# Attention score scheduling: the sample items' score matmuls issued four at a time, two items to each PSUM bank

A Trainium2 kernel in raw Bass, reviewed for correctness before it was run.

## The reference

~~~python
import math, functools
import jax, jax.numpy as jnp
from jax import lax
import numpy as np
D_MODEL = 1024
BATCH = 1
SEQ = 512
DEPTH = 1
DEC_BATCH = 1
DEC_SEQ = 256
PAST_LEN = 128
D_MIX = D_MODEL
D_ATT = D_MIX // 2
D_CONV = D_MIX - D_ATT
ATT_HEAD_DIM = 64
N_ATT_HEADS = D_ATT // (2 * ATT_HEAD_DIM)
N_MAPS = 2 * N_ATT_HEADS
V_HEAD_DIM = 2 * ATT_HEAD_DIM
CONV_WIDTH = 3
D_IN = 3 * D_ATT + 3 * D_CONV
Q_BLOCK = 128
NUM_BUCKETS = 32
MAX_DISTANCE = 128
N_GROUPS = 4
EXPERTS_PER_GROUP = 4
N_EXPERTS = N_GROUPS * EXPERTS_PER_GROUP
TOP_K_IN_GROUP = 2
D_EXPERT = 256
PLE_DIM = 256
EPS = 1e-6
kernel_name = "hymba_diffattn_shortconv_hmoe_encoder"
def rmsnorm(x, g):
    xf = x.astype(jnp.float32)
    y = xf * lax.rsqrt(jnp.mean(xf * xf, axis=-1, keepdims=True) + EPS)
    return (y * g.astype(jnp.float32)).astype(x.dtype)
def t5_bucket(rel):
    half = NUM_BUCKETS // 2
    max_exact = half // 2
    ret = (rel > 0).astype(jnp.int32) * half
    n = jnp.abs(rel)
    nf = jnp.maximum(n, 1).astype(jnp.float32)
    large = max_exact + (jnp.log(nf / max_exact) / math.log(MAX_DISTANCE / max_exact)
                         * (half - max_exact)).astype(jnp.int32)
    large = jnp.minimum(large, half - 1)
    return ret + jnp.where(n < max_exact, n, large)
def diff_attention(q, k, v, lam, rel_bias):
    B, _, S, d = q.shape
    nb = S // Q_BLOCK
    scale = 1.0 / math.sqrt(ATT_HEAD_DIM)
    q_blocks = q.reshape(B, N_MAPS, nb, Q_BLOCK, d).transpose(2, 0, 1, 3, 4)
    starts = jnp.arange(nb, dtype=jnp.int32) * Q_BLOCK
    k_pos = jnp.arange(S, dtype=jnp.int32)
    def one_block(args):
        qb, start = args
        q_pos = start + jnp.arange(Q_BLOCK, dtype=jnp.int32)
        bucket = t5_bucket(k_pos[None, :] - q_pos[:, None])
        bias = rel_bias[bucket].astype(jnp.float32).transpose(2, 0, 1)
        s = jnp.einsum('bhqd,bhkd->bhqk', qb, k).astype(jnp.float32) * scale + bias[None]
        p = jax.nn.softmax(s, axis=-1).reshape(B, N_ATT_HEADS, 2, Q_BLOCK, S)
        a = (p[:, :, 0] - lam * p[:, :, 1]).astype(v.dtype)
        return jnp.einsum('bhqk,bhkv->bhqv', a, v)
    o = lax.map(one_block, (q_blocks, starts))
    return o.transpose(1, 0, 3, 2, 4).reshape(B, S, N_ATT_HEADS, V_HEAD_DIM)
def short_conv3(h, w):
    hp = jnp.pad(h, ((0, 0), (1, 1), (0, 0)))
    return w[0] * hp[:, :-2] + w[1] * hp[:, 1:-1] + w[2] * hp[:, 2:]
def hier_moe(h, w_group, b_group, w_erouter, b_erouter, w_gate_up, w_down):
    B, S, D = h.shape
    t = h.reshape(B * S, D)
    g_logits = (t @ w_group + b_group).astype(jnp.float32)
    p_group = jax.nn.softmax(g_logits, axis=-1)
    g_idx = jnp.argmax(p_group, axis=-1)
    g_w = jnp.max(p_group, axis=-1)
    e_logits = (t @ w_erouter + b_erouter).astype(jnp.float32).reshape(-1, N_GROUPS, EXPERTS_PER_GROUP)
    e_sel = jnp.take_along_axis(e_logits, g_idx[:, None, None], axis=1)[:, 0]
    p_exp = jax.nn.softmax(e_sel, axis=-1)
    top_v, top_i = lax.top_k(p_exp, TOP_K_IN_GROUP)
    top_v = top_v / jnp.sum(top_v, axis=-1, keepdims=True)
    expert_id = g_idx[:, None] * EXPERTS_PER_GROUP + top_i
    combine = jnp.sum(jax.nn.one_hot(expert_id, N_EXPERTS, dtype=jnp.float32)
                      * (g_w[:, None] * top_v)[..., None], axis=1).astype(h.dtype)
    out = jnp.zeros_like(t)
    for e in range(N_EXPERTS):
        gu = t @ w_gate_up[e]
        y = (jax.nn.silu(gu[:, :D_EXPERT]) * gu[:, D_EXPERT:]) @ w_down[e]
        out = out + combine[:, e:e + 1] * y
    return out.reshape(B, S, D)
def encode(x, p, norm_mix, w_in, q_norm, k_norm, lambda_q1, lambda_k1, lambda_q2, lambda_k2,
           attn_sub_norm, conv_w, w_out, rel_bias, norm_ffn, w_group, b_group, w_erouter, b_erouter,
           w_gate_up, w_down, w_ple_proj, w_ple_gate, ple_norm):
    B, S, _ = x.shape
    for i in range(DEPTH):
        h = rmsnorm(x, norm_mix[i])
        z = h @ w_in[i]
        q, k, v, b_g, c_g, xc = jnp.split(
            z, [D_ATT, 2 * D_ATT, 3 * D_ATT, 3 * D_ATT + D_CONV, 3 * D_ATT + 2 * D_CONV], axis=-1)
        q = rmsnorm(q.reshape(B, S, N_MAPS, ATT_HEAD_DIM), q_norm[i]).transpose(0, 2, 1, 3)
        k = rmsnorm(k.reshape(B, S, N_MAPS, ATT_HEAD_DIM), k_norm[i]).transpose(0, 2, 1, 3)
        v = v.reshape(B, S, N_ATT_HEADS, V_HEAD_DIM).transpose(0, 2, 1, 3)
        lambda_init = 0.8 - 0.6 * math.exp(-0.3 * i)
        lam = (jnp.exp(jnp.sum(lambda_q1[i].astype(jnp.float32) * lambda_k1[i].astype(jnp.float32)))
               - jnp.exp(jnp.sum(lambda_q2[i].astype(jnp.float32) * lambda_k2[i].astype(jnp.float32)))
               + lambda_init)
        o_att = diff_attention(q, k, v, lam, rel_bias)
        o_att = (rmsnorm(o_att, attn_sub_norm[i]) * (1.0 - lambda_init)).reshape(B, S, D_ATT)
        o_conv = b_g * short_conv3(c_g * xc, conv_w[i])
        x = x + jnp.concatenate([o_att, o_conv], axis=-1) @ w_out[i]
        h = rmsnorm(x, norm_ffn[i])
        x = x + hier_moe(h, w_group[i], b_group[i], w_erouter[i], b_erouter[i], w_gate_up[i], w_down[i])
        e = rmsnorm(p[i] @ w_ple_proj[i], ple_norm[i])
        x = x + jax.nn.sigmoid(x @ w_ple_gate[i]) * e
    return x
def setup_inputs(seed: int = 0) -> dict:
    key = jax.random.key(seed)
    ks = jax.random.split(key, 26)
    f32 = jnp.float32
    nrm = lambda k, shape, s: jax.random.normal(k, shape, f32) * s
    gain = lambda k, shape: 1.0 + 0.02 * jax.random.normal(k, shape, f32)
    return {
        "x_prompt": nrm(ks[0], (BATCH, SEQ, D_MODEL), 1.0),
        "x_sample": nrm(ks[1], (DEC_BATCH, DEC_SEQ, D_MODEL), 1.0),
        "p_prompt": nrm(ks[2], (DEPTH, BATCH, SEQ, PLE_DIM), 1.0),
        "p_sample": nrm(ks[3], (DEPTH, DEC_BATCH, DEC_SEQ, PLE_DIM), 1.0),
        "norm_mix": gain(ks[4], (DEPTH, D_MODEL)),
        "w_in": nrm(ks[5], (DEPTH, D_MODEL, D_IN), D_MODEL ** -0.5),
        "q_norm": gain(ks[6], (DEPTH, ATT_HEAD_DIM)),
        "k_norm": gain(ks[7], (DEPTH, ATT_HEAD_DIM)),
        "lambda_q1": nrm(ks[8], (DEPTH, ATT_HEAD_DIM), 0.1),
        "lambda_k1": nrm(ks[9], (DEPTH, ATT_HEAD_DIM), 0.1),
        "lambda_q2": nrm(ks[10], (DEPTH, ATT_HEAD_DIM), 0.1),
        "lambda_k2": nrm(ks[11], (DEPTH, ATT_HEAD_DIM), 0.1),
        "attn_sub_norm": gain(ks[12], (DEPTH, V_HEAD_DIM)),
        "conv_w": nrm(ks[13], (DEPTH, CONV_WIDTH, D_CONV), CONV_WIDTH ** -0.5),
        "w_out": nrm(ks[14], (DEPTH, D_MIX, D_MODEL), D_MIX ** -0.5),
        "rel_bias": nrm(ks[15], (NUM_BUCKETS, N_MAPS), 0.1),
        "norm_ffn": gain(ks[16], (DEPTH, D_MODEL)),
        "w_group": nrm(ks[17], (DEPTH, D_MODEL, N_GROUPS), D_MODEL ** -0.5),
        "b_group": nrm(ks[18], (DEPTH, N_GROUPS), 0.01),
        "w_erouter": nrm(ks[19], (DEPTH, D_MODEL, N_EXPERTS), D_MODEL ** -0.5),
        "b_erouter": nrm(ks[20], (DEPTH, N_EXPERTS), 0.01),
        "w_gate_up": nrm(ks[21], (DEPTH, N_EXPERTS, D_MODEL, 2 * D_EXPERT), D_MODEL ** -0.5),
        "w_down": nrm(ks[22], (DEPTH, N_EXPERTS, D_EXPERT, D_MODEL), D_EXPERT ** -0.5),
        "w_ple_proj": nrm(ks[23], (DEPTH, PLE_DIM, D_MODEL), PLE_DIM ** -0.5),
        "w_ple_gate": nrm(ks[24], (DEPTH, D_MODEL, D_MODEL), D_MODEL ** -0.5),
        "ple_norm": gain(ks[25], (DEPTH, D_MODEL)),
    }
def reference(x_prompt, x_sample, p_prompt, p_sample, norm_mix, w_in, q_norm, k_norm,
              lambda_q1, lambda_k1, lambda_q2, lambda_k2, attn_sub_norm, conv_w, w_out, rel_bias,
              norm_ffn, w_group, b_group, w_erouter, b_erouter, w_gate_up, w_down,
              w_ple_proj, w_ple_gate, ple_norm):
    layer = functools.partial(
        encode, norm_mix=norm_mix, w_in=w_in, q_norm=q_norm, k_norm=k_norm,
        lambda_q1=lambda_q1, lambda_k1=lambda_k1, lambda_q2=lambda_q2, lambda_k2=lambda_k2,
        attn_sub_norm=attn_sub_norm, conv_w=conv_w, w_out=w_out, rel_bias=rel_bias,
        norm_ffn=norm_ffn, w_group=w_group, b_group=b_group, w_erouter=w_erouter,
        b_erouter=b_erouter, w_gate_up=w_gate_up, w_down=w_down,
        w_ple_proj=w_ple_proj, w_ple_gate=w_ple_gate, ple_norm=ple_norm)
    y_prompt = layer(x_prompt, p_prompt)
    y_sample = layer(x_sample, p_sample)
    return (y_prompt, y_sample)
_drawn_inputs = setup_inputs
def setup_inputs(seed=0):
    import zlib
    import numpy as np
    out = dict(_drawn_inputs(seed))
    spreads = {}
    factors = {'q_norm': 3.594,
     'k_norm': 2.901,
     'lambda_k1': 8.0,
     'lambda_q2': 8.0,
     'attn_sub_norm': 4.706,
     'norm_ffn': 2.847,
     'b_group': 6.245,
     'b_erouter': 5.25,
     'ple_norm': 7.369}
    for name, (base, spread) in spreads.items():
        noise = np.random.default_rng([zlib.crc32(name.encode()), seed]).standard_normal(out[name].shape)
        drawn = base * np.exp(spread * noise) if base else spread * noise
        out[name] = __import__('jax').numpy.asarray(drawn.astype(out[name].dtype))
    for name, factor in factors.items():
        out[name] = (out[name] * factor).astype(out[name].dtype)
    return out
~~~

## The kernel before

This version passed the check below.

Parts that the change does not touch are left out, as marked.

~~~python
from contextlib import ExitStack
import numpy as np
import concourse.bass as bass
from concourse import mybir
F32 = mybir.dt.float32
F32R = mybir.dt.float32r
F16 = mybir.dt.float16
I32 = mybir.dt.int32
U32 = mybir.dt.uint32
ALU = mybir.AluOpType
ACT = mybir.ActivationFunctionType
AX_X = mybir.AxisListType.X
P = 128
D = 1024
KD = D // P
SEQS = (512, 256)
TOK = sum(SEQS)
TILES = TOK // P
PROMPT_TILES = SEQS[0] // P
D_ATT = 512
HEADS = 4
MAPS = 2 * HEADS
HD = 64
VD = 128
BUCKETS = 32
MAX_DISTANCE = 128
G = 4
EPG = 4
E = G * EPG
DE = 256
PLE = 256
EPS = 1e-6
LAMBDA_INIT = 0.2
N = 512
ROUTES = G + E
PAIRS = 2 * TOK
OVER_TILES = PAIRS // (P + 1)
MOE_TILES = E + OVER_TILES
LOOP_TILE = E - 1
SKIP = 2048
LEVELS = TOK // P
COLS = 1 + LEVELS * E
MOE_ORDER = list(range(E))
CONV_B, X_B, GATE_B, Q_B, K_B, V_B = range(6)
IN_UNITS, OUT_UNITS, PLE_UNITS, MOE_UNITS, FIN_UNITS = 24, 8, 2, 6, 8
# ... lines 46 to 48 left out
WS = 8
RS = 6
GW = 896
REL = 1024
C_ID, C_DESC, C_D16, C_THR = 0, 128, 132, 148
C_T = C_THR + LEVELS + 1
C_ONE, C_SEQ = C_T + E, C_T + 2 * E
L_IOTA, L_TOK = 0, P
L_N = L_TOK + 2 * TILES
SETS = OVER_TILES + 2
C_N = C_SEQ + SETS
# ... lines 60 to 84 left out
RUNS = bucket_runs()
def build(nc, x, xT, pT, w_in, w_out, w_ple, w_moe, w_gate, w_route, gains, cols, rows, rel_bias,
          consts, counts, late, zeros, y_prompt, y_sample):
    bias_dram = nc.dram_tensor("bias_table", (MAPS, REL), F32, kind="Internal").ap()
    scale_dram = nc.dram_tensor("row_scale", (TILES, P), F32, kind="Internal").ap()
    bias_rows = nc.dram_tensor("bias_rows", (MAPS, P, REL), F32, kind="Internal").ap()
    h2_dram = nc.dram_tensor("h2_rows", (TOK, D), F32, kind="Internal").ap()
    x2_dram = nc.dram_tensor("x2_rows", (TOK, D), F32, kind="Internal").ap()
    y_dram = nc.dram_tensor("moe_rows", (PAIRS, D), F32, kind="Internal").ap()
    ctx = ExitStack()
    with ctx:
        base = 16512
        sizes = dict(W=WS * 8192, RAW=RS * 4096, A=49152, R1=12288, R2=12288, R3=12288, R4=12288,
                     TMP=8192, X=7168, S=9568)
# ... lines 99 to 105 left out
        def sm(name, n, dt=F32):
            t = sb(name, [P, n], dt, "S", small[0])
            small[0] += (4 * n + 31) // 32 * 32
            assert small[0] <= sizes["S"], small[0]
            return t
        W = sb("w_split", [P, WS, 2, 2, N], F32R, "W")
        RAW = sb("w_raw", [P, RS, 2, N], F32, "RAW")
        hTp = sb("h_T_prompt", [P, 2, KD, SEQS[0]], F32R, "A")
        hTs = sb("h_T_sample", [P, 2, KD, SEQS[1]], F32R, "A", 32768)
        xTr = [sb(f"x_T{j}", [P, 2, TOK], F32, r, o_) for j, (r, o_) in enumerate(
            (("R2", 0), ("R2", 6144), ("R4", 0), ("R4", 6144)))]
# ... lines 117 to 124 left out
        v = sb("v_tok", [P, TILES, N], F32, "R1")
        qT = [sb(f"q_T{i}", [P, HEADS, P], F32, "R3", 4096 * i) for i in range(TILES)]
        gcs = sb("conv_out", [P, TILES, 2, 4, P], F32, "R3")
        gc = [gcs[:, i, 1] for i in range(TILES)]
        rs = [sb("row_scale_prompt", [P, SEQS[0]], F32, "R4"),
              sb("row_scale_sample", [P, SEQS[1]], F32, "R4", 4096)]
        rs2 = [sb("row_scale2_prompt", [P, SEQS[0]], F32, "R4", 8192),
               sb("row_scale2_sample", [P, SEQS[1]], F32, "R4", 5120)]
        x2 = [sb(f"x2_{i}", [P, D], F32, "R3", 4096 * i) for i in range(TILES)]
        relb = sb("relb", [MAPS, BUCKETS], F32, "R3")
# ... lines 135 to 190 left out
        def rt(name, *shape, dt=F32):
            n = int(np.prod(shape))
            t = sb(name, [P, *shape], dt, "X", roff[0])
            roff[0] += ((2 if dt == F16 else 4) * n + 31) // 32 * 32
            assert roff[0] <= 6720
            return t
        r_ov = rt("r_ov", E, LEVELS - 1)
# ... lines 198 to 204 left out
        p_ge, p_hl = rt("pair_ge", 6, LEVELS + 1), rt("pair_hl", 6, LEVELS - 1)
        assert roff[0] <= 4864, roff[0]
        roff[0] = 6528
        r_ge = rt("r_ge", TILES, G)
# ... lines 209 to 216 left out
        def gt(name, *shape, dt=F32):
            n = int(np.prod(shape))
            t = sb(name, [P, *shape], dt, "S", small[0] + goff[0])
            goff[0] += ((2 if dt == F16 else 4) * n + 31) // 32 * 32
            assert goff[0] <= 4096
            return t
        cl = gt("late_sb", L_N)
# ... lines 224 to 258 left out
        bank = [ctx.enter_context(nc.psum_tensor(f"bank{i}", [P, N], F32)) for i in range(8)]
        def sem(name):
            return ctx.enter_context(nc.semaphore(name))
# ... lines 262 to 282 left out
        toep_ld = [sem(f"toep_loaded{i}") for i in range(HEADS)]
        pe_s, d_s, a_e, d_a = (sem(n) for n in (
            "pe_scores", "dve_scores", "act_exp", "dve_a"))
        pe_at, a_at, pe_o, a_o = (sem(n) for n in (
# ... lines 287 to 348 left out
        LAST = E - 1
        LATE = MOE_ORDER[LAST - 2]
        assert MOE_ORDER[LAST - 1] == LATE + 1
        PIECES = [((2 * (i % 2), 0, N), (2 * (i % 2) + 1, N, D)) for i in range(TILES - 1)] + [
            ((2, 0, N), (3, N, N + N // 2), (1, N + N // 2, D))]
        PICKS = (0, 1, 2, 0, 3, 4, 5)
        PICK_OF = (0, 1, 2, 4, 5, 6)
        CONSUMED = [(1, j) for j in range(4)] + [(2, j) for j in range(4)] + [(1, 4), (1, 5)]
# ... lines 357 to 359 left out
        STREAM = [u for u in CONSUMED if u[0] > 1] + [(LAST + 1, g) for g in range(FIN_UNITS)]
        AT = {u: k for k, u in enumerate(STREAM)}
        WSLOT = {(1, j): 2 + (j + 2) % 6 for j in range(6)}
# ... lines 363 to 406 left out
            nc.vector.wait_ge(hi_done, u + 1)
            nc.vector.tensor_tensor(W[:, u % WS, 1], raw(u)[0], f(W[:, u % WS, 0]),
                                    ALU.subtract).then_inc(lo_done, 1)
        def three(out, hi, lo, whi, wlo, first, last):
            nc.tensor.matmul(out, hi, whi, start=first, stop=False)
            nc.tensor.matmul(out, lo, whi, start=False, stop=False)
            return nc.tensor.matmul(out, hi, wlo, start=False, stop=last)
        def parts(i):
            return (hTp, i) if i < PROMPT_TILES else (hTs, i - PROMPT_TILES)
        def t_ready(eng, m):
            eng.wait_ge(t_free[m % 4], m // 4 + 1)
        TJ = {Q_B: 0, K_B: 6}
        def span(i):
            return ((slice(i, i + 1), slice(0, SEQS[0]), 0) if i < 4 else
                    (slice(2 * i - 8, 2 * i - 6), slice(SEQS[0], TOK), 1))
        def across(out, i, k, w, first, last):
            for c in range(*span(i)[0].indices(4)):
                if i < 4:
                    o_, xh, xl = out[:], hTp[:, 0, k], hTp[:, 1, k]
                else:
                    o_, xh, xl = (out[:, (c % 2) * SEQS[1]:(c % 2 + 1) * SEQS[1]], hTs[:, 0, k],
                                  hTs[:, 1, k])
                once = i < 4 or c % 2 == 0
                done = i < 4 or c % 2 == 1
                nc.tensor.matmul(o_, w[:, 0, k % 2, tk(c)], xh, start=first and once, stop=False)
                nc.tensor.matmul(o_, w[:, 0, k % 2, tk(c)], xl, start=False, stop=False)
                ins = nc.tensor.matmul(o_, w[:, 1, k % 2, tk(c)], xh, start=False, stop=last and done)
            return ins
        def keys(i):
            return (0, SEQS[0]) if i < PROMPT_TILES else (SEQS[0], SEQS[1])
        ITEMS = [(0, 0), (0, 1), (1, 0), (2, 0), (3, 0), (1, 1), (2, 1), (3, 1)] + [
            (h, i) for i in range(2, TILES) for h in range(HEADS)]
        NI = len(ITEMS)
        VP = PROMPT_TILES
        V_AT = {1 + j: j for j in range(4)}
        LATE_UNITS = {2 + j: OUT0 + 4 + j for j in range(4)}
        LAST_ITEM = [max(w for w in range(NI) if ITEMS[w][1] == i) for i in range(TILES)]
        O_AT = {LAST_ITEM[i] + 2: i for i in range(TILES)}
        CONV_AT = {**{5: (0, 0), 6: (0, 1)},
                   **{9 + 4 * i + half: (i + 1, half) for i in range(4) for half in range(2)}}
        ATT_AT = {7 + 4 * i + half: (i, half) for i in range(TILES - 1) for half in range(2)}
        STAT_AT = {9 + 4 * i: i for i in range(4)}
        H2_AT = {10 + 4 * i: i for i in range(4)}
        SPLIT_AT = {7 + 4 * i: i + 1 for i in range(5)}
        PLE_BANK = ((5, 6), (1, 2), (5, 6), (1, 2), (5, 6), (3, 5))
        ROUTE_AT = {13 + 4 * i: i for i in range(3)}
        TOP_AT = {14 + 4 * i + part: (i, part) for i in range(3) for part in range(3)}
        FIRST_HI = (0, 1, 3, 2)
        block = ctx.enter_context(nc.Block())
        @block.sync
        def _(sp):
            def unit(src, u):
                dst, loaded, _ = raw(u)
                if u >= RS:
                    sp.wait_ge(lo_done, u - RS + 1)
                sp.dma_start(dst, src).then_inc(loaded, 16)
            def x_row(i):
                if i >= 3:
                    sp.wait_ge(a_xq, i - 2)
                elif i == 2:
                    sp.wait_ge(a_xh, 4)
                sp.dma_start(xrow[i % 3][:], x[tk(i)]).then_inc(xrow_ld[i % 3], 16)
            def toeplitz(h):
                src = bass.AP(bias_rows.tensor, 2 * h * P * REL + P,
                              [[REL - 1, P], [P * REL, 2], [1, GW]])
                sp.dma_start(toep[h][:], src).then_inc(toep_ld[h], 16)
            sp.dma_start(xTr[0][:, 0], xT[0, :, 0]).then_inc(part_ld[0], 16)
# ... lines 474 to 481 left out
            for u in range(4, PLE0):
# ... lines 483 to 492 left out
                if u == 10:
                    sp.wait_ge(b_st, 32)
                    for q in range(2):
                        sp.dma_start(rs[q][:], bass.AP(scale_dram.tensor, q * SEQS[0], [[0, P], [1, SEQS[q]]])
                                     ).then_inc(rs_ld, 16)
                    sp.dma_start(bias_rows, bass.AP(bias_dram.tensor, 0, [[REL, MAPS], [0, P], [1, REL]])
# ... lines 499 to 544 left out
            for i in range(1, TILES):
                if i == TILES - 1:
                    sp.wait_ge(d_s, 2 * (NI - 1))
                    for j in (0, 1, 3):
                        first_unit(j)
                x_again(i)
                store_x2(i - 1)
                if i < TILES - 1:
# ... lines 553 to 555 left out
                    moe_unit((2, i - 1))
            sp.wait_ge(pe_o, NI)
            sp.dma_start(p_raw[:], pT).then_inc(p_ld, 16)
            for j in range(4, 6):
# ... lines 560 to 606 left out
            for u in STREAM:
                if (u[0] > 5 or u in ((5, 4), (5, 5))) and u[0] <= LAST:
                    moe_unit(u)
            for g in range(4):
# ... lines 611 to 644 left out
            for i in range(TILES):
# ... lines 646 to 648 left out
                if i == 0:
                    for j in range(4, TILES):
                        x2_again(j)
                dst = y_prompt[tk(i)] if i < PROMPT_TILES else y_sample[tk(i - PROMPT_TILES)]
                for q, (_, c0, c1) in enumerate(PIECES[i]):
                    sp.wait_ge(d_out, 2 * i + q + 1)
                    sp.dma_start(dst[:, c0:c1], outb[:, c0:c1]).then_inc(o_st[c0 // N], 16)
            sp.wait_ge(o_st[0], 16 * TILES)
            sp.wait_ge(o_st[1], 16 * (TILES + 1))
        @block.gpsimd
        def _(pool):
            pool.memset(mhalf[:], -0.5).then_inc(g_sum, 1)
            pool.wait_ge(g_sum, 1)
            pool.wait_ge(c_ld, 16 * 6)
            for k, c0, c1 in RUNS:
                pool.tensor_scalar(bias_sb[:, c0:c1], relb[:, k:k + 1].broadcast_to([MAPS, c1 - c0]),
                                   -1.0, None, ALU.mult).then_inc(g_sum, 1)
            steps = [1 + len(RUNS)]
# ... lines 667 to 678 left out
            def x2_std(i):
                ss = x2_ssq[:, i:i + 1]
                pool.wait_ge(a_x2, i + 1)
                inv_root(ss, 1, EPS).then_inc(g_x2, 1)
            for w in range(NI + 1):
                if w in O_AT:
                    o_std(O_AT[w])
# ... lines 686 to 688 left out
            x2_std(TILES - 2)
            pool.wait_ge(pe_o, NI)
            pool.memset(xg[0][:], 0.0).then_inc(gch, 1)
            pool.wait_ge(d_p, 1)
# ... lines 693 to 767 left out
        def _(act):
            act.dma_start(colv[:, 0:15 + 2 * KD], cols).then_inc(gain_ld, 16)
            def x_hi(k):
                if k == 1:
                    act.wait_ge(xrow_ld[2], 16)
                elif k % 2 == 0:
                    act.wait_ge(part_ld[k // 2], 16)
                act.activation(hTp[:, 0, k], xTr[k // 2][:, k % 2, 0:SEQS[0]], ACT.Copy,
                               scale=colv[:, 23 + k:24 + k]).then_inc(a_xh, 1)
            def x_hi_sample(k):
                act.activation(hTs[:, 0, k], xTr[k // 2][:, k % 2, SEQS[0]:TOK], ACT.Copy,
                               scale=colv[:, 23 + k:24 + k]).then_inc(a_xh, 1)
            def x_square(i):
# ... lines 781 to 816 left out
            def exps(w):
                nk = keys(ITEMS[w][1])[1]
                for m in range(2):
                    act.wait_ge(d_s, 2 * w + m + 1)
                    s = s_sb[w % 2][m][:, 0:nk]
                    act.activation(s, s, ACT.Exp, bias=mn[:, 2 * w + m:2 * w + m + 1], scale=-1.0,
# ... lines 823 to 866 left out
            def evac_aT(w):
                nk = keys(ITEMS[w][1])[1]
                act.wait_ge(pe_at, w + 1)
                if w >= 2:
                    act.wait_ge(pe_o, w - 1)
                act.activation(aT[w % 2][:, 0:nk], bank[7][:, 0:nk], ACT.Copy).then_inc(a_at, 1)
            def o_out(w):
                h, i = ITEMS[w]
# ... lines 875 to 903 left out
            def x2T_out(i, half, b=7):
# ... lines 905 to 909 left out
                act.activation(x2Ts[i][:, 4 * half:4 * half + 4], bank[b][:].rearrange(
                    "p (k t) -> p k t", k=4), ACT.Copy).then_inc(a_h2, 1)
            for w in range(1, NI + 1):
                if w - 1 in O_AT:
                    mix_hi(O_AT[w - 1])
# ... lines 915 to 919 left out
                if w in LATE_UNITS:
                    slot_free(act, LATE_UNITS[w])
                    split_hi(LATE_UNITS[w])
                if 2 <= w < NI:
                    exps(w)
                evac_aT(w - 1)
# ... lines 926 to 940 left out
            def last_stats(half):
                c = slice(half * N, (half + 1) * N)
                act.wait_ge(d_x2, 2 * (TILES - 1) + half + 1)
                act.activation(ple[0][:, c], x2[TILES - 1][:, c], ACT.Square, scale=D ** -0.5,
                               accum_out=(x2_part[:], x2_ssq[:, TILES - 1:TILES])[half]).then_inc(a_x2, 1)
            o_out(NI - 1)
            x2_stats(TILES - 2)
            x2T_out(TILES - 2, 0, 3)
# ... lines 949 to 1103 left out
            for i in range(TILES):
                if i + 1 < TILES:
                    x3T_hi(i + 1)
                for q, (b, c0, c1) in enumerate(PIECES[i]):
                    act.wait_ge(pe_g, 2 * i + q + 1)
                    if i >= 1:
                        act.wait_ge(d_out, 2 * (i - 1) + c0 // N + 1)
                    act.activation(sig[:, c0:c1], bank[b][:, 0:c1 - c0], ACT.Sigmoid).then_inc(a_g2, 1)
        @block.vector
        def _(dve):
# ... lines 1114 to 1120 left out
            def x_lo(k):
                dve.wait_ge(a_xh, 2 * k + 2 if k else 1)
                dve.scalar_tensor_tensor(out=hTp[:, 1, k], in0=xTr[k // 2][:, k % 2, 0:SEQS[0]],
                                         scalar=colv[:, 23 + k:24 + k], in1=f(hTp[:, 0, k]),
                                         op0=ALU.mult, op1=ALU.subtract).then_inc(d_xl, 1)
            def x_lo_sample(k):
                dve.wait_ge(a_xh, 2 * k + 3)
                dve.scalar_tensor_tensor(out=hTs[:, 1, k], in0=xTr[k // 2][:, k % 2, SEQS[0]:TOK],
                                         scalar=colv[:, 23 + k:24 + k], in1=f(hTs[:, 0, k]),
                                         op0=ALU.mult, op1=ALU.subtract).then_inc(d_xl, 1)
# ... lines 1131 to 1160 left out
            def conv(i, n):
                cs, ts, sample = span(i)
                c_ = cT[:, cs, ts]
                wide = [1 + sample, SEQS[sample]]
                if i == 0:
                    dve.wait_ge(rs_ld, 32)
# ... lines 1167 to 1187 left out
                dve.wait_ge(pe_acc, n + 1)
                if i == 0:
                    dve.wait_ge(b_st, 48)
                if sample:
                    out = gcs[:, 4:6, 1, cs].rearrange("p t c n -> p c t n")
                    a, b_ = (bank[n % 3][:].rearrange("p (c t n) -> p c t n", c=2, t=2),
                             convT[:, cs, ts].rearrange("p c (t n) -> p c t n", t=2))
                else:
                    out = gcs[:, 0:4, 1, i]
                    a, b_ = (bank[n % 3][:].rearrange("p (t n) -> p t n", t=4),
                             convT[:, i, ts].rearrange("p (t n) -> p t n", t=4))
                dve.tensor_tensor(out, a, b_, ALU.mult).then_inc(acc_free[n % 3], 1)
            def qk_out(b, i):
                m = TJ[b] + i
                dve.wait_ge(pe_t, m + 1)
                if b == Q_B:
                    ins = dve.tensor_scalar(qT[i][:], tbank(m), colv[:, 0:1], -HD ** -0.5,
                                            ALU.mult, ALU.mult)
                else:
                    ins = dve.tensor_scalar(kT[:, :, tk(i)], tbank(m), colv[:, 1:2], None, ALU.mult)
                ins.then_inc(t_free[m % 4], 1)
            def scores(w):
                h, i = ITEMS[w]
                nk = keys(i)[1]
                qt = i if i < PROMPT_TILES else i - PROMPT_TILES
                c0 = 384 - P * qt
                if i == 0:
                    dve.wait_ge(toep_ld[h], 16)
                if w >= 2:
                    dve.wait_ge(pe_at, w - 1)
                for m in range(2):
                    dve.wait_ge(pe_s, 2 * w + m + 1)
                    dve.tensor_tensor_reduce(s_sb[w % 2][m][:, 0:nk],
                                             bank[3 + 2 * (w % 2) + m][:, 0:nk],
                                             toep[h][:, m, c0:c0 + nk], 1.0, 3.0e38,
                                             ALU.add, ALU.min,
                                             mn[:, 2 * w + m:2 * w + m + 1]).then_inc(d_s, 1)
            def combine(w):
                nk = keys(ITEMS[w][1])[1]
                dve.wait_ge(a_e, 2 * w + 2)
                link(dve.reciprocal(rz[:, 2 * w:2 * w + 2], Z[:, 2 * w:2 * w + 2]))
                link(dve.scalar_tensor_tensor(out=ratio[:, w:w + 1], in0=Z[:, 2 * w:2 * w + 1],
                                              scalar=lam[:, 2:3], in1=rz[:, 2 * w + 1:2 * w + 2],
                                              op0=ALU.mult, op1=ALU.mult))
                s0, s1 = (s_sb[w % 2][m][:, 0:nk] for m in range(2))
                dve.scalar_tensor_tensor(out=s0, in0=s1, scalar=ratio[:, w:w + 1], in1=s0,
                                         op0=ALU.mult, op1=ALU.add).then_inc(d_a, 1)
            def split_conv_lo(i):
                dve.wait_ge(a_mixc, i + 1)
                dve.tensor_tensor(conv_lo[i][:], gc[i], f(conv_hi[i % 2][:]),
                                  ALU.subtract).then_inc(d_mixc, 1)
            for b in range(6):
                for i in range(TILES if b < V_B else VP):
                    n = TILES * b + i
                    if b == X_B:
                        conv(i, n)
                    elif b == GATE_B:
                        gate_mul(i, n)
                    elif b in (Q_B, K_B):
                        r = n - TILES * Q_B
                        ss = qk_ss[:, 8 * r:8 * r + 8]
                        if r == 0:
                            dve.wait_ge(a_xq, TILES)
                        elif i == 0:
                            qk_out(Q_B, TILES - 1)
                        dve.wait_ge(a_sq, r + 1)
                        dve.reduce_sum(ss, sq_tmp[:].rearrange("p (m d) -> p m d", m=MAPS),
# ... lines 1255 to 1261 left out
                        dve.tensor_tensor(tok_tmp[i % 2][:].rearrange("p (m d) -> p m d", m=MAPS),
                                          bank[n % 3][:].rearrange("p (m d) -> p m d", m=MAPS),
                                          ss.unsqueeze(2).broadcast_to([P, MAPS, HD]),
                                          ALU.mult).then_inc(acc_free[n % 3], 1)
                    elif b == V_B and i == 0:
                        qk_out(K_B, TILES - 1)
                    elif b == V_B and i == 2:
                        scores(0)
                    elif b == V_B and i == 3:
                        combine(0)
                    if b > CONV_B and i < 4:
                        split_lo(4 * (b + 1) + i)
                if b == CONV_B:
# ... lines 1275 to 1345 left out
            def top(i, part):
# ... lines 1347 to 1362 left out
                else:
                    best(r_O[:, 1, i], r_lem[:], r_m2[:, i:i + 1])
                    dve.tensor_tensor(r_M[:, i], r_O[:, 0, i], r_O[:, 1, i], ALU.add).then_inc(d_m, 1)
                    if i + 1 < TILES:
                        dve.wait_ge(d_m, i + 1)
                        link(dve.tensor_tensor(r_C[:, i + 1], r_C[:, i], r_M[:, i], ALU.add))
            scores(1)
            link(dve.memset(r_C[:, 0], 0.0))
            link(dve.memset(slots[:], float(SKIP)))
            for w in range(1, NI + 1):
                if w - 1 in O_AT:
                    mix_lo(O_AT[w - 1])
                if w in ROUTE_AT:
                    logits(ROUTE_AT[w])
                if 2 <= w < NI:
                    scores(w)
                if w in LATE_UNITS:
                    split_lo(LATE_UNITS[w])
# ... lines 1381 to 1388 left out
                if w in SPLIT_AT:
                    split_conv_lo(SPLIT_AT[w])
                if w in ROUTE_AT and ROUTE_AT[w]:
                    if ROUTE_AT[w] == 1:
                        dve.wait_ge(late_ld, 48)
                    tile_hots(ROUTE_AT[w] - 1)
                if w in TOP_AT:
                    top(*TOP_AT[w])
                if w < NI:
                    combine(w)
            logits(TILES - 3)
# ... lines 1400 to 1629 left out
            for i in range(TILES):
                ple_gain(i)
                if i == 0:
                    x3T_lo(2)
                    x3(3)
                    x3(4)
                    dve.wait_ge(g_es, 1)
                for q, (_, c0, c1) in enumerate(PIECES[i]):
                    c = slice(c0, c1)
                    dve.wait_ge(a_g2, 2 * i + q + 1)
                    if i >= 1:
                        dve.wait_ge(o_st[c0 // N], 16 * i)
                    link(dve.scalar_tensor_tensor(out=outb[:, c], in0=sig[:, c],
                                                  scalar=e_ssq[:, i:i + 1], in1=ple[i][:, c],
                                                  op0=ALU.mult, op1=ALU.mult))
                    dve.tensor_tensor(outb[:, c], outb[:, c], x2[i][:, c],
                                      ALU.add).then_inc(d_out, 1)
                if 0 < i < TILES - 2:
                    x3T_lo(i + 2)
                if 0 < i < len(PICKS) - 4:
                    x3(i + 4)
        @block.tensor
        def _(pe):
            def turn(out, src, k, inc, first=0):
                for q in range(k):
                    ins = pe.transpose(out[:, q * P:(q + 1) * P], src[:, (first + q) * P:(first + q + 1) * P],
                                       ident)
                ins.then_inc(inc, 1)
            def t_bank(m):
                if m >= 4:
                    pe.wait_ge(t_free[m % 4], m // 4)
                return bank[3 + m % 4]
            def scores(w):
                h, i = ITEMS[w]
                k0, nk = keys(i)
                if w >= 2:
                    pe.wait_ge(d_s, 2 * (w - 1))
                for c in range(0, nk, 256):
                    for m in range(2):
                        r = slice(m * HD, (m + 1) * HD)
                        ins = pe.matmul(bank[3 + 2 * (w % 2) + m][:, c:c + 256], qT[i][r, h, :],
                                        kT[r, h, k0 + c:k0 + c + 256], start=True, stop=True)
                        if c + 256 == nk:
                            ins.then_inc(pe_s, 1)
            def turn_a(w):
                nk = keys(ITEMS[w][1])[1]
                pe.wait_ge(d_a, w + 1)
                if w >= 1:
                    pe.wait_ge(a_at, w)
                turn(bank[7], s_sb[w % 2][0], nk // P, pe_at)
            def pv(w):
                h, i = ITEMS[w]
                k0, nk = keys(i)
                pe.wait_ge(a_at, w + 1)
                if w >= 1:
                    pe.wait_ge(a_o, 2 * w)
                for q in range(nk // P):
                    ins = pe.matmul(bank[0][:, 0:VD], aT[w % 2][:, q * P:(q + 1) * P],
                                    v[:, k0 // P + q, h * VD:(h + 1) * VD],
                                    start=(q == 0), stop=(q == nk // P - 1))
                ins.then_inc(pe_o, 1)
            def out_part(i, half, ks, hi, lo):
                for k in ks:
                    u = OUT0 + 4 * half + k // 2
                    if i == 0 and k % 2 == 0:
                        pe.wait_ge(lo_done, u + 1)
                    w = W[:, u % WS]
                    ins = three(bank[1 + half][:], hi[:, k % 4], lo[:, k % 4],
                                w[:, 0, k % 2], w[:, 1, k % 2], k == 0, k == KD - 1)
                    if k == KD - 1:
                        ins.then_inc(pe_wo, 1)
                    elif i == TILES - 1 and k % 2:
                        ins.then_inc(w_used, 1)
            def conv_part(i, half, ks=range(4)):
# ... lines 1704 to 1720 left out
            for u, i, ks in ([(0, i, (k,)) for k in range(2) for i in range(TILES)]
                             + [(u, i, (2 * u, 2 * u + 1)) for u in range(1, 4) for i in range(TILES)]):
                    for k in ks:
                        if i == k == 0:
                            continue
                        if i == 0:
                            pe.wait_ge(d_xl, 2 * k + 2)
                            if k > 0:
                                pe.wait_ge(lo_done, u + 1)
                        elif i == PROMPT_TILES:
                            pe.wait_ge(d_xl, 2 * k + 3)
                        ins = across(bank[i], i, k, W[:, u], k == 0, k == KD - 1)
                    if u == 3:
                        ins.then_inc(pe_acc, 1)
                    elif i == TILES - 1 and k % 2:
                        ins.then_inc(w_used, 1)
            pe.wait_ge(c_ld, 16 * 6)
            def project(b, i, ks):
                n = TILES * b + i
                if ks[0] == 0 and n >= 3:
                    pe.wait_ge(acc_free[n % 3], n // 3)
                h_, q = parts(i)
                for k in ks:
                    u = 4 * b + k // 2
                    if i == 0 and k % 2 == 0:
                        pe.wait_ge(lo_done, u + 1)
                    w = W[:, u % WS]
# ... lines 1748 to 1752 left out
                    if k == KD - 1:
                        ins.then_inc(pe_acc, 1)
                    elif i == TILES - 1 and k % 2:
                        ins.then_inc(w_used, 1)
            for b in range(1, 6):
                for i in range(TILES if b < V_B else VP):
                    n = TILES * b + i
                    project(b, i, range(KD))
                    pb, pi = divmod(n - 1, TILES)
                    if n >= 1 and pb in TJ:
                        m = TJ[pb] + pi
                        src = tok_tmp[pi % 2]
                        out = t_bank(m)
                        pe.wait_ge(acc_free[(n - 1) % 3], (n - 1) // 3 + 1)
                        turn(out, src, 4, pe_t)
                    if b == V_B and i == 1:
                        for m in range(TJ[Q_B] + 2, TJ[K_B] + TILES):
                            t_ready(pe, m)
                        scores(0)
                        scores(1)
            def turn_o(i):
                pe.wait_ge(d_on, i + 1)
# ... lines 1775 to 1777 left out
                turn(bank[b], x2[i], 4, pe_h2, 4 * half)
            def ranks(out, i):
                pe.matmul(out, halves16[:, 0], r_M[:, i], start=True, stop=False)
                return pe.matmul(out, halves16[:, 1], r_C[:, i], start=False, stop=True)
            def router(i, b=7):
                for k in range(KD):
                    if k % 4 == 0:
                        pe.wait_ge(a_h2, 2 * i + k // 4 + 1)
                    ins = pe.matmul(bank[b][:, 0:ROUTES], x2Ts[i][:, k], wr[:, k],
                                    start=(k == 0), stop=(k == KD - 1))
                if 2 <= i < TILES - 1:
                    pe.wait_ge(d_hot, i - 1)
                    for j in range(2):
                        ins = pe.matmul(bank[b][:, 64:64 + LEVELS * E], t_rank_hot[:, j],
                                        t_hot[:, j].rearrange("p l e -> p (l e)"),
                                        start=(j == 0), stop=(j == 1))
                if 1 <= i < TILES - 2:
                    pe.wait_ge(d_m, i)
                    ins = ranks(bank[b][:, 32:32 + E], i - 1)
                ins.then_inc(pe_r, 1)
            def chunk(w, part):
                if w in V_AT:
                    project(V_B, VP + part, (2 * V_AT[w], 2 * V_AT[w] + 1))
                elif w in CONV_AT:
                    conv_part(*CONV_AT[w], range(2 * part, 2 * part + 2))
                elif w in ATT_AT:
                    att_part(*ATT_AT[w], range(4 + 2 * part, 6 + 2 * part))
            for n in range(TILES * V_B + 1, TILES * V_B + VP):
                pe.wait_ge(acc_free[n % 3], n // 3 + 1)
            for w in range(1, NI + 1):
                if w == 5:
                    for n in range(34, 36):
                        pe.wait_ge(acc_free[n % 3], n // 3 + 1)
                if 2 <= w < NI and w % 2 == 0:
                    scores(w)
                    scores(w + 1)
                chunk(w, 0)
                if w - 1 in O_AT:
                    pe.wait_ge(d_mix, O_AT[w - 1] + 1)
                for half in range(2):
                    if w - 1 - half in H2_AT:
                        pe.wait_ge(a_h2, 2 * H2_AT[w - 1 - half] + half + 1)
                if w - 3 in H2_AT:
                    pe.wait_ge(d_r, H2_AT[w - 3] + 1)
                turn_a(w - 1)
                chunk(w, 1)
                pv(w - 1)
                if w in O_AT:
                    turn_o(O_AT[w])
                for half in range(2):
                    if w - half in H2_AT:
                        turn_x2(H2_AT[w - half], half)
                if w - 2 in H2_AT:
                    router(H2_AT[w - 2])
            conv_part(TILES - 1, 0)
            turn_x2(TILES - 2, 0, 3)
            pe.wait_ge(d_r, TILES - 2)
            turn_o(TILES - 1)
            conv_part(TILES - 1, 1)
            turn_x2(TILES - 2, 1, 4)
            att_part(TILES - 1, 0)
            pe.wait_ge(a_o, 2 * NI)
            router(TILES - 2, 0)
            att_part(TILES - 1, 1)
            def ple_proj(i, halves=(0, 1), ks=(0, 1)):
                for half in halves:
                    u = PLE0 + half
                    if i == 0:
                        pe.wait_ge(lo_done, u + 1)
# ... lines 1847 to 1941 left out
            def down(t):
# ... lines 1943 to 1950 left out
                for half in range(2):
                    pe.wait_ge(a_y, 2 * (t - 2) + half + 1)
                    unit_split(t, 4 + half)
                    down_half(half, WSLOT[t, 4 + half], actT_last if t == LAST else actT).then_inc(pe_y, 1)
                    if t == LAST - 1 and half == 0:
                        turn_act(LAST)
            pe.wait_ge(a_ple, 2 * TILES - 1)
# ... lines 1958 to 2009 left out
            def gate(i, q):
                b, c0, c1 = PIECES[i][q]
                half, c = c0 // N, slice(c0 % N, c0 % N + c1 - c0)
                if half == 0:
                    pe.wait_ge(d_x3t, 2 * i + 1)
                if i >= 2:
                    pe.wait_ge(a_g2, 2 * (i - 1) + 2 if q == 2 else 2 * (i - 2) + q + 1)
                for k in range(KD):
                    g = 4 * half + k // 2
                    if i == 0 and half == 1 and k in (5, 7):
                        turn_x3(1, (k // 2 - 2,))
                    if half == 0 and k == 4:
                        pe.wait_ge(d_x3t, 2 * i + 2)
                    if i == 0 and k % 2 == 0:
                        pe.wait_ge(lo_done, MOE0 + AT[LAST + 1, g] + 1)
                    w = W[:, WSLOT[LAST + 1, g]]
                    ins = three(bank[b][:, 0:c1 - c0], x3T[i % 2][0][:, k], x3T[i % 2][1][:, k],
                                w[:, 0, k % 2, c], w[:, 1, k % 2, c], k == 0, k == KD - 1)
                ins.then_inc(pe_g, 1)
            for half in range(2):
                turn_first(half)
            for i in range(TILES):
                gate(i, 0)
                if i + 1 < TILES and i:
                    turn_x3(i + 1)
                for q in range(1, len(PIECES[i])):
# ... lines 2036 to 2040 left out
def kernel(**inputs):
# ... lines 2042 to 2081 left out
    for name, arr in data.items():
        arr = np.ascontiguousarray(arr)
        arrays[f"in_{name}"] = arr
        args[name] = nc.dram_tensor(f"in_{name}", arr.shape, mybir.dt.from_np(arr.dtype),
                                    kind="ExternalInput").ap()
    for name, s in (("y_prompt", SEQS[0]), ("y_sample", SEQS[1])):
        args[name] = nc.dram_tensor(f"out_{name}", (s, D), F32, kind="ExternalOutput").ap()
    build(nc, **args)
    r = _run(nc, [arrays], core_ids=[0])
    return tuple(np.asarray(r.results[0][f"out_{n}"]).reshape(1, s, D)
                 for n, s in (("y_prompt", SEQS[0]), ("y_sample", SEQS[1])))
~~~

## The change

The sample items have only 256 keys, so one item's scores fill half of a PSUM bank. The change packs items w and w+2 into the two halves of banks 3 to 6 through `scores_at(w)`. The tensor engine can then issue four sample items in one burst, at trips 16 and 20, instead of two every second trip. The Vector engine reads each item from its own half, and each burst waits until the previous group of four has been read.

~~~diff
--- before.py
+++ after.py
@@ -436,8 +436,13 @@
             return (0, SEQS[0]) if i < PROMPT_TILES else (SEQS[0], SEQS[1])
         ITEMS = [(0, 0), (0, 1), (1, 0), (2, 0), (3, 0), (1, 1), (2, 1), (3, 1)] + [
             (h, i) for i in range(2, TILES) for h in range(HEADS)]
         NI = len(ITEMS)
+        FULL = sum(i < PROMPT_TILES for _, i in ITEMS)
+        assert FULL % 4 == 0 and all(i < PROMPT_TILES for _, i in ITEMS[:FULL])
+        SCORES_AT = {**{w: 2 for w in range(2, FULL, 2)}, **{w: 4 for w in range(FULL, NI, 4)}}
+        def scores_at(w):
+            return SEQS[1] * (w // 2 % 2) if w >= FULL else 0
         VP = PROMPT_TILES
         V_AT = {1 + j: j for j in range(4)}
         LATE_UNITS = {2 + j: OUT0 + 4 + j for j in range(4)}
         LAST_ITEM = [max(w for w in range(NI) if ITEMS[w][1] == i) for i in range(TILES)]
@@ -1217,9 +1222,9 @@
                     dve.wait_ge(pe_at, w - 1)
                 for m in range(2):
                     dve.wait_ge(pe_s, 2 * w + m + 1)
                     dve.tensor_tensor_reduce(s_sb[w % 2][m][:, 0:nk],
-                                             bank[3 + 2 * (w % 2) + m][:, 0:nk],
+                                             bank[3 + 2 * (w % 2) + m][:, scores_at(w):scores_at(w) + nk],
                                              toep[h][:, m, c0:c0 + nk], 1.0, 3.0e38,
                                              ALU.add, ALU.min,
                                              mn[:, 2 * w + m:2 * w + m + 1]).then_inc(d_s, 1)
             def combine(w):
@@ -1662,13 +1667,14 @@
             def scores(w):
                 h, i = ITEMS[w]
                 k0, nk = keys(i)
                 if w >= 2:
-                    pe.wait_ge(d_s, 2 * (w - 1))
+                    pe.wait_ge(d_s, 2 * (4 * (w // 4) if nk < N else w - 1))
+                c0 = scores_at(w)
                 for c in range(0, nk, 256):
                     for m in range(2):
                         r = slice(m * HD, (m + 1) * HD)
-                        ins = pe.matmul(bank[3 + 2 * (w % 2) + m][:, c:c + 256], qT[i][r, h, :],
+                        ins = pe.matmul(bank[3 + 2 * (w % 2) + m][:, c0 + c:c0 + c + 256], qT[i][r, h, :],
                                         kT[r, h, k0 + c:k0 + c + 256], start=True, stop=True)
                         if c + 256 == nk:
                             ins.then_inc(pe_s, 1)
             def turn_a(w):
@@ -1807,11 +1813,11 @@
             for w in range(1, NI + 1):
                 if w == 5:
                     for n in range(34, 36):
                         pe.wait_ge(acc_free[n % 3], n // 3 + 1)
-                if 2 <= w < NI and w % 2 == 0:
-                    scores(w)
-                    scores(w + 1)
+                if w in SCORES_AT:
+                    for j in range(SCORES_AT[w]):
+                        scores(w + j)
                 chunk(w, 0)
                 if w - 1 in O_AT:
                     pe.wait_ge(d_mix, O_AT[w - 1] + 1)
                 for half in range(2):
~~~

## The check

The check is the build for the chip, then a run in the instruction-level simulator with its race detector on. The run must end, and the outputs must be finite and agree with the reference within bounds. The ways it can end:

A. it passes
B. a data race: two accesses to the same memory (SBUF, PSUM or DRAM) that nothing orders, a PSUM bank conflict among them
C. a semaphore race: a wait that different increments can meet, or an increment or clear that is not ordered with a wait and can change what the wait sees
D. deadlock or hang: instructions wait on each other for ever, whether the build finds the cycle, the simulator stops, or the run times out
E. NaN or inf turns up in an output or on the way
F. wrong values: finite, but they differ from the reference by more than the check allows
G. a read of memory that was never written or still holds another tile's data, or an access out of bounds
H. the build refuses the kernel: no space, an operand or instruction that the hardware rules do not allow, or a check of the builder such as low-precision accumulation
I. the chip stops the program with an error

## The review, before the run

**Numbers.** `NI` is 24. Items 0–15 are prompt items, so `FULL` is 16; items 16–23 have `nk` = 256. `SCORES_AT` is {2,4,…,14: 2, 16: 4, 20: 4}; with scores(0) and scores(1) issued earlier, every item is issued once and in order. `scores_at` gives 0 for 16, 17, 20, 21 and 256 for 18, 19, 22, 23. Items 16 and 18 share banks 3/4; 17 and 19 share 5/6. Producer and consumer use the same offset, and 256+256 stays inside the bank.

**Counts.** Each item still adds two to `pe_s`, since `c + 256 == nk` holds at c=0 for sample items. `d_s` also gets two per item. Each has one producing engine, in program order, so its thresholds are unambiguous.

**Deadlock.** The new wait is 32 for items 16–19 and 40 for 20–23. The old scores(17) and scores(21) already waited for 32 and 40 in these same trips. Vector scores(15) needs `pe_s` from PE trip 14 and `pe_at` 14 from PE trip 14. scores(19) needs `pe_at` 18, from PE trip 18. No cycle appears.

**Across groups.** scores(20) writes banks 3/4 after `d_s` ≥ 40, when items 16–19 have all been read. scores(16) starts after items 14 and 15 are read. These are safe for whole banks.

**Within a group: the least trusted place.** PE at trip 16 issues 16, 17, 18, 19 back to back, and all four wait only for `d_s` ≥ 32. As soon as item 16's first matmul finishes, `pe_s` is 33 and the Vector engine may pass `dve.wait_ge(pe_s, 2 * w + m + 1)`. It then reads bank 3, columns 0:256, on all 128 partitions, while PE goes on to write item 18 into bank 3, columns 256:512. Bank 4 has the same pair for m=1.

Another wait might order the two. Vector scores(16) also waits `pe_at` ≥ 15, but that is turn_a(14) in PE trip 15, before the burst. combine(15) waits on `a_e` only, and turn_a(15) depends on that combine. In the other direction, scores(18) would need `d_s` ≥ 34 to follow the read, but asks only for 32. So the read and the write are unordered both ways.

Items 17 and 19 escape: scores(17) waits `pe_at` ≥ 16, which is turn_a(15), issued after the burst. The second group repeats the fault: scores(20) waits `pe_at` ≥ 19, from PE trip 19, so it is unordered with item 22's writes.

The columns are disjoint, so no byte is shared. The Trainium skill's page "PSUM — Partial Sum Buffer" says that is not enough: a TensorE write and a VectorE read in one bank and quadrant collide whatever the columns, so guarding must be by bank. The old code alternated whole banks here. `PIECES` likewise puts the last tile's third piece in bank 1 rather than in the free half of bank 3.

Timing leaves room for overlap. After `d_s` = 32 the Vector engine still does `top` and combine(15), while PE streams eight matmuls.

**Written-bits.** Every score matmul has `start=True, stop=True`; item 18's start clears bits over the bank but not item 16's data. The prompt items already did this with c=0 and c=256.

**Other buffers.** `qT` and `kT` are all ready before scores(0) through `t_ready`, so earlier reads are safe. `s_sb` reuse is still held by `pe_at`, w-1. Post-loop reuse of banks 3/4 by `turn_x2` follows turn_a(23), hence all score reads. Numerics are unchanged.

The remaining doubt is whether the race detector counts PSUM by bank or by byte.

A 22%, B 71%, C 1%, D 2%, E 0.5%, F 1.5%, G 1%, H 0.5%, I 0.5%

Forecast: B

## The result

The version failed with a data race.

~~~text
PsumBankConflict: PSUM bank conflict (core 0): DVE READ(bank3) and the earlier PE WRITE(bank3) both use PSUM bank 3, partitions 0-31, and nothing orders them: the earlier instruction is PE instruction #1423 and engine DVE is only synchronized with PE instructions through #1419. Two engines may not access one 2048-byte PSUM bank within the same 32-partition quadrant at the same time, reads included and whether or not their bytes overlap (here partitions 0-127 on PE and 0-127 on DVE): the bank is one single-ported RAM per partition and the hardware does not arbitrate. On trn2 the NEFF runs to completion and NRT reports TRAINIUM_NC_ERROR_TYPE_PSUM_COLLISION (NRT_EXEC_COMPLETED_WITH_ERR, code 1004), a colliding read can return corrupted data and a colliding Activation or DVE write is mostly dropped; measured for every pairing of a PE write, an Activation read or write and a DVE read or write in one block, clean across quadrants and across banks. Order the two with a semaphore wait, or put them on different banks. (neuron-cc's scheduler fences such pairs, in a pass concourse does not run; Tile serializes the accesses to each PSUM bank.)
Prior Instruction I-5631 :  PE Matmult wait:S[dve_scores]>=32 out=[dt.float32@bank3_set+256:[[512, 128], [1, 256]]] in=[dt.float32@k_T_66_set+2048:[[3072, 64], [1, 256]], dt.float32@q_T4_72_set+256:[[512, 64], [1, 128]]] start_tensor_calc=True stop_tensor_calc=True tile_size=(64, 128) tile_position=(0, 0)  update:S[pe_scores]++1
Current Instruction I-2959 : DVE TENSOR_TENSOR_REDUCE_ADD_MIN wait:S[pe_scores]>=33 out=[dt.float32@s0_0_110_set:[[512, 128], [1, 256]], dt.float32@mn_242_set+32:[[48, 128], [1, 1]]] in=[dt.float32@bank3_set:[[512, 128], [1, 256]], dt.float32@toep0_87_set+384:[[1792, 128], [1, 256]], 300000000000000000000000000000000000000, 1] isa_opcode=174 verify=True op_name=TENSOR_TENSOR_REDUCE_ADD_MIN rd1_en=True subdim=0 shape=CustomDveShape.TTSS imm2=0.0 row=2 perf_max=0 stateful=False 
~~~

## The repair

A later version passed the same check. Against the failing version:

~~~diff
--- before.py
+++ after.py
@@ -1215,19 +1215,19 @@
                 h, i = ITEMS[w]
                 nk = keys(i)[1]
                 qt = i if i < PROMPT_TILES else i - PROMPT_TILES
                 c0 = 384 - P * qt
                 if i == 0:
                     dve.wait_ge(toep_ld[h], 16)
                 if w >= 2:
                     dve.wait_ge(pe_at, w - 1)
                 for m in range(2):
-                    dve.wait_ge(pe_s, 2 * w + m + 1)
+                    dve.wait_ge(pe_s, 8 * (w // 4 + 1) if w >= FULL else 2 * w + m + 1)
                     dve.tensor_tensor_reduce(s_sb[w % 2][m][:, 0:nk],
                                              bank[3 + 2 * (w % 2) + m][:, scores_at(w):scores_at(w) + nk],
                                              toep[h][:, m, c0:c0 + nk], 1.0, 3.0e38,
                                              ALU.add, ALU.min,
                                              mn[:, 2 * w + m:2 * w + m + 1]).then_inc(d_s, 1)
             def combine(w):
                 nk = keys(ITEMS[w][1])[1]
                 dve.wait_ge(a_e, 2 * w + 2)
                 link(dve.reciprocal(rz[:, 2 * w:2 * w + 2], Z[:, 2 * w:2 * w + 2]))
~~~

## Why

**The fault.** The change puts two items into the two halves of one PSUM bank and issues both in one burst. For items 16 and 20, no wait holds the Vector engine's read until the other half is written too.

The lines that cause it, taken together:

- `SCORES_AT` maps trips 16 and 20 to 4, so the tensor engine runs scores(16), (17), (18) and (19) in a row.
- `scores_at(w)` gives 0 for items 16 and 17 and 256 for items 18 and 19. The bank is still `3 + 2 * (w % 2) + m`, so items 16 and 18 share banks 3 and 4.
- `pe.wait_ge(d_s, 2 * (4 * (w // 4) if nk < N else w - 1))` asks for 32 for all four items. That means "item 15 has been read" and says nothing of item 16.
- `dve.wait_ge(pe_s, 2 * w + m + 1)` was left as it was. For w=16, m=0 it asks for 33.

Each sample item is two matmuls, m=0 then m=1, and each adds one to `pe_s`. Item 16's m=0 matmul brings the count to 33. The four matmuls in order from there are item 16 m=1, item 17 m=0, item 17 m=1 and item 18 m=0. The tool says the Vector engine is synchronised through PE #1419 and that the write is #1423, exactly four later.

The operands name the same pair:

- The write goes to `bank3_set+256` from `q_T4_72_set+256`. With rows of `HEADS` × 128 that is i=4, h=2, which is item 18. Its wait is `S[dve_scores]>=32`.
- The read waits for `S[pe_scores]>=33` and puts its minimum at `mn_242_set+32`, which is `2 * 16`, so it is item 16.

The tool calls the write the earlier instruction, but no semaphore puts it before or after the read. The bytes are disjoint, and the tool counts that as no excuse.

In the version before, items 16 and 18 also used the same bank. There scores(18) waited for `d_s` ≥ 34, so item 16 had been read first.

**The repair.** One line changes: for `w >= FULL` the Vector engine now waits for `8 * (w // 4 + 1)`. That is 40 for items 16–19 and 48 for items 20–23. Two increments for each of items 0–19 make 40, and for items 0–23 make 48, so every read of a group starts after the last matmul of its burst.

The tensor engine's existing wait covers the other side. scores(20) asks for `d_s` ≥ 40, which is reached only when items 16–19 have all been read. Writes and reads of each group now alternate by bank, so this cures the fault and does not merely silence the check.

It adds no cycle. The burst's own waits ask for reads of earlier items, so each threshold (40, then 48) is reached without any read of the current group.

For items 17 and 21 the stricter wait looks redundant. Their Vector reads already wait for a `turn_a` issued after the burst (`pe_at` ≥ 16 and ≥ 20). The line that pairs the column offset between the engines, `scores_at(w):scores_at(w) + nk`, is correct and stays unchanged.

**Not settled.** The message names one conflict. By the same arithmetic, bank 4 for items 16 and 18, and banks 3 and 4 for items 20 and 22, had it too; no run shows these separately. Nothing shown says what the repair does to the running time.

## On a chip

It can do harm: the Trainium skill's page "PSUM — Partial Sum Buffer" reports that a TensorE write and a VectorE read at disjoint columns of one bank and quadrant raise `PSUM_COLLISION` when they overlap in time, and the reader mostly gets wrong data. Whether these two instructions would overlap on a given run depends on timing, which nothing shown measures.

## The review in hindsight

The forecast was right, and the review named the pair that the tool reported: item 18's write into bank 3 against item 16's read of it. The deciding step was to set both thresholds side by side, "scores(18) would need `d_s` ≥ 34 to follow the read, but asks only for 32", and to rule out the other wait, `pe_at` ≥ 15, as coming from a transpose before the burst.

Its remaining doubt, whether the detector counts by bank or by byte, is closed by the tool's "whether or not their bytes overlap".

One step is weak: "Timing leaves room for overlap. After `d_s` = 32 the Vector engine still does `top` and combine(15), while PE streams eight matmuls." Work that delays the Vector engine also gives the burst more time to finish before the read, so by itself it does not show an overlap. The conflict rests on missing order, not on timing, and the argument did not need it.

The review could also have noted that the consumer's threshold, unchanged by the change, was one place for a fix, and the repair was made there.

## What to carry to other kernels

When a change packs two independent results into one PSUM bank, work out the semaphore order per bank and quadrant, not per column range: disjoint columns do not make a TensorE write and a VectorE read safe. When several producer steps are gathered into one burst, look at the consumer's wait too; a threshold that means "my data is written" does not by itself order the read after the burst's later writes into the same bank. Put numbers to both waits for each pair of items that shares a bank, first in one direction and then in the other.
